# A change to a kernel

A Trainium2 kernel in raw Bass. Each change is traced through the code before it is run; then its result is given, and at the end why.

## The inputs

From the reference program:

~~~python
D_MODEL = 1024
BATCH = 1
SEQ = 256
DEPTH = 2
GRID_W = 64
CTX_LEN = 256
HEAD_DIM = 64
ROPE_THETA = 10000.0
Q_BLOCK = 128
MLA_HEADS = 8
MLA_Q_RANK = 256
MLA_KV_RANK = 128
MLA_NOPE = 64
MLA_ROPE = 32
MLA_V = 64
SWA_HEADS = 8
SWA_KV_HEADS = 2
SWA_GROUP = SWA_HEADS // SWA_KV_HEADS
WINDOW = 128
DIFF_HEADS = D_MODEL // (2 * HEAD_DIM)
D_FF = 2816
ALPHA = (2 * DEPTH) ** 0.25
BETA = (8 * DEPTH) ** -0.25
LN_EPS = 1e-5
RMS_EPS = 1e-6
NEG_INF = -1e30
N_EVEN = (DEPTH + 1) // 2
N_ODD = DEPTH // 2
EVEN_Q_SIZES = (MLA_Q_RANK, SWA_HEADS * HEAD_DIM)
EVEN_KV_SIZES = (MLA_KV_RANK, MLA_ROPE, SWA_KV_HEADS * HEAD_DIM, SWA_KV_HEADS * HEAD_DIM)
EVEN_Q_COLS = sum(EVEN_Q_SIZES)
EVEN_IN = EVEN_Q_COLS + sum(EVEN_KV_SIZES)
EVEN_OUT = MLA_HEADS * MLA_V + SWA_HEADS * HEAD_DIM
DIFF_QK_COLS = DIFF_HEADS * 2 * HEAD_DIM
ODD_IN = 3 * DIFF_QK_COLS
ODD_OUT = DIFF_HEADS * 2 * HEAD_DIM
DEPTH_2 = 1
D_MIX = 2 * D_MODEL
D_SSD = D_MIX // 2
D_SC = D_MIX - D_SSD
CHUNK = 128
def setup_inputs(seed=0):
    out = dict(first_inputs(seed))
    for name, value in second_inputs(seed + 1).items():
        if name != "x":
            out[name + "_2"] = value
    return out
def setup_inputs(seed=0):
    import zlib
    import numpy as np
    out = dict(_drawn_inputs(seed))
    spreads = {}
    factors = {'b_mod': 4.126,
     'ffn_conv_b': 6.977,
     'mla_q_norm': 8.0,
     'mla_w_qb': 3.184,
     'mla_kv_norm': 8.0,
     'swa_sink': 8.0,
     'diff_lam_q1': 3.116,
     'diff_lam_k2': 5.614,
     'diff_subln_g': 35.689,
     'sc_norm_2': 3.288,
     'norm_ffn_2': 2.896,
     'router_group_b_2': 33.216,
     'router_expert_b_2': 3.875,
     'norm_final_2': 22.785}
    for name, (base, spread) in spreads.items():
        noise = np.random.default_rng([zlib.crc32(name.encode()), seed]).standard_normal(out[name].shape)
        drawn = base * np.exp(spread * noise) if base else spread * noise
        out[name] = __import__('jax').numpy.asarray(drawn.astype(out[name].dtype))
    for name, factor in factors.items():
        out[name] = (out[name] * factor).astype(out[name].dtype)
    return out
~~~

## The kernel

This version passes the check below. Parts that the changes do not touch are left out, as marked.

~~~python
import math
from contextlib import ExitStack, nullcontext
import numpy as np
import concourse.bass as bass
from concourse import mybir
F32 = mybir.dt.float32
F32R = mybir.dt.float32r
ALU = mybir.AluOpType
ACT = mybir.ActivationFunctionType
AX = mybir.AxisListType
D = 1024
F = 2816
NF = F // 128
S = 256
NT = 272
# ... lines 16 to 21 left out
SLOTS = 3
SLOT = 2048
# ... lines 24 to 29 stand in the diff
TILES = (1, 0, 3, 2)
def vec_layout():
    at, n = {}, 0
# ... lines 33 to 41 left out
        at[name] = (n, cols)
# ... lines 43 to 45 left out
    at, n = {}, 0
# ... lines 47 to 52 left out
        at[name] = (n, cols)
# ... lines 54 to 74 left out
    at, n = const_layout()
# ... lines 76 to 118 left out
FIRST_TILES = ((0, 128, "kept.qa", 0), (128, 128, "kept.qa", 1), (256, 128, "kept.kv"), (320, 96, "kept.kr"),
               (416, 128, "kept.ks"), (544, 128, "kept.vs"))
FIRST = 672
def chunk_plan():
# ... lines 123 to 141 left out
    p += ffn_plan(1)
    p += [(("win", i), 2048) for i in range(24)]
# ... lines 144 to 152 stand in the diff
def ffn_plan(l):
    p = []
# ... lines 155 to 164 left out
def pack_k(w):
    k, m = w.shape
    return w.reshape(k // 128, 128, m).transpose(1, 0, 2).reshape(128, -1)
def host_chunk(x, key):
    kind = key[0]
# ... lines 170 to 202 left out
    if kind == "win":
        w = x["w_in_2"][0]
        bch = w[:, 3088:].reshape(D, 3, 8, 128).transpose(0, 2, 1, 3).reshape(D, 3072)
        i = key[1]
        return pack_k(w[:, 256 * i:256 * i + 256] if i < 12 else bch[:, 256 * (i - 12):256 * (i - 12) + 256])
    if kind == "wout":
        half, i = key[1:]
        return pack_k(x["w_out_2"][0][1024 * half:1024 * half + 1024, 256 * i:256 * i + 256])
    if kind in ("eg", "eu"):
# ... lines 212 to 218 stand in the diff
        for s in range(2):
            a[32 * j + s, 2 * j + s] = 1.0
# ... lines 221 to 230 left out
    at, n = vec_layout()
# ... lines 232 to 269 left out
    def up(self, name, *key):
        signal = name.split(".")[0]
        assert self.home.setdefault(signal, self.engine) == self.engine, name
        n = self.count[signal] = self.count.get(signal, 0) + 1
        assert self.value.setdefault((name,) + key, n) == n, (name, key)
        return (self.final[signal] if self.final else None), 1
    def at(self, name, *key):
        if not self.final:
            return None, 1
        return self.final[name.split(".")[0]], self.value[(name,) + key]
class Banks:
    def __init__(self):
        self.of = {}
        self.begin()
    def begin(self):
        self.order, self.freed = list(range(8)), {}
    def take(self, *key):
        self.of[key] = self.order.pop(0)
        return self.of[key], self.freed.get(self.of[key])
    def give(self, bank, *mark):
        self.order.append(bank)
        self.freed[bank] = mark
class Count:
    def step(self, *args, **kw):
        return self
    def If_ne(self, *args):
        return nullcontext()
# ... lines 297 to 300 left out
    dma_start = wait_ge = then_inc = reg_load = alloc_register = step
def build(nc, wts, xin, meta, vecs, conds, csts, out):
    vat, nv = vec_layout()
    cat, ncst = const_layout()
    plan = chunk_plan()
    index = {key: n for n, (key, _) in enumerate(plan)}
    with ExitStack() as ctx:
        sb = lambda name, shape: ctx.enter_context(nc.sbuf_tensor(name, shape, F32))
        sem = lambda name: ctx.enter_context(nc.semaphore(name))
        X = sb("X", [128, 8, 512])
        XF = X.rearrange("p a b -> p (a b)")
        base = nc.sbuf_base - 4 * 8 * 512
        mrow = sb("mrow", [128, 512])
        assert nc.sbuf_base == base + 4 * (8 * 512 + 512)
        late_x = nc.alloc_sbuf_tensor_at("late_x", [128, 4096 - 8 * NT + 512], F32, offset=base + 4 * 8 * NT)
        base = nc.sbuf_base
        ring = sb("ring", [128, SLOTS * SLOT])
        WH, WL = (ctx.enter_context(nc.sbuf_tensor(n, [128, SPLITS * SLOT], F32R)) for n in ("WH", "WL"))
        HH, HL = (ctx.enter_context(nc.sbuf_tensor(n, [128, 16 * NT], F32R)) for n in ("HH", "HL"))
        deep_size = (SLOTS + 2 * SPLITS) * SLOT + 32 * NT
        assert nc.sbuf_base == base + 4 * deep_size
        deep = nc.alloc_sbuf_tensor_at("deep", [128, deep_size], F32, offset=base)
# ... lines 323 to 328 stand in the diff
        vec = sb("vec", [128, nv])
        modv = [sb(f"modv{l}", [128, 48, 2]) for l in range(2)]
# ... lines 331 to 336 left out
        flag = ctx.enter_context(nc.sbuf_tensor("flag", [128, 1], mybir.dt.int32))
        sides = ctx.enter_context(nc.sbuf_tensor("sides", [128, 2 * NP], mybir.dt.int32))
        ps = ctx.enter_context(nc.psum_tensor("ps", [128, 8, 512], F32))
        s_w = [sem(f"s_w{i}") for i in range(SLOTS + 5)]
        s_v, s_c, s_m, s_cd, s_out, s_over = (
# ... lines 342 to 347 stand in the diff
        def V(name, i=0, n=1):
            return vec[:, vat[name][0] + i:vat[name][0] + i + n]
        def C(name, n=None):
            return cst[:, cat[name][0]:cat[name][0] + (n or cat[name][1])]
        def B(*key):
            return ps[:, banks.of[key], :]
# ... lines 354 to 384 left out
        turn, chunk_of_turn = [], []
# ... lines 386 to 400 left out
        def act_high(e, n, ahead=3):
# ... lines 402 to 409 left out
        def dve_low(e, n, ahead=2):
# ... lines 411 to 418 left out
        def weights(e, n):
# ... lines 420 to 424 left out
        def pe_warm(e, b, n, x):
            for _ in range(n):
                e.matmul(ps[:, b, :], x[:, 0:128], x[:, 0:512], start=True, stop=True)
# ... lines 428 to 431 left out
        def two_tiles(e, n, w, o, x, name, by_k, arrive=None):
            order = [(m, k) for k in range(8) for m in range(2)] if by_k else [(m, k) for m in range(2) for k in range(8)]
# ... lines 434 to 438 left out
                    t.then_inc(*(up("used", n) if m else up("tile", *name)))
# ... lines 440 to 448 left out
                        t.then_inc(*(up("used", cs[0]) if m else up("tile", *names[0])))
# ... lines 450 to 458 left out
                t.then_inc(*(up("used", cs[1]) if m else up("tile", *names[1])))
# ... lines 460 to 684 left out
        def pe_out_pair(e, key, src, arrive, n, tag):
            c = index[key + (0,)]
            bs = [bank(e, "out", key, m) for m in range(2)]
# ... lines 688 to 690 left out
        def pe_out(e, key, nk, src, arrive, n, mt_per, l, tag, mean=True, pair=False):
# ... lines 692 to 706 left out
                    t.then_inc(*(up("used", c) if m == mt_per - 1 else up("tile", *key, j)))
# ... lines 708 to 736 left out
        def act_out(e, key, mt_per, tag=None):
# ... lines 738 to 751 left out
                    e.wait_ge(*(at("used", c) if m == mt_per - 1 else at("tile", *key, j)))
# ... lines 753 to 773 left out
        def pe_ffn(e, F_):
            l, n = F_.l, F_.n
            H = parts(8, n)
            for half in range(2):
                if half == 0:
                    bs = [(bank(e, "gate", l, f), bank(e, "up", l, f)) for f in range(2)]
# ... lines 780 to 849 left out
                    e.tensor_tensor(F_.SG[:, z, :], F_.SG[:, z, :], B("up", l, f)[:, 0:n],
                                    ALU.mult).then_inc(*up("gated", l, f))
# ... lines 852 to 923 left out
        def pe_inputs(e):
# ... lines 925 to 927 left out
            bs = [bank(e, *name) for _, _, *name in FIRST_TILES]
# ... lines 929 to 975 left out
        def pe_tiles(e, c, tiles, ends=True, n=512):
# ... lines 977 to 982 left out
                t.then_inc(*(up("used", c) if ends and x == len(tiles) - 1 else up("tile", *name)))
# ... lines 984 to 1030 left out
            done = [at("used", index["abk", 3]) if name[0] == "kept.vs" else at("tile", *name) for _, _, *name in FIRST_TILES]
# ... lines 1032 to 1219 left out
        def pe_scores(e, j):
            kind, p, lat, qt = UNITS[j]
            bs = [bank(e, "scores", j, s) for s in range(2)]
# ... lines 1223 to 1391 left out
                    t.then_inc(*(up("used", n) if c else up("tile", "vd", i)))
# ... lines 1393 to 1414 left out
                    act_keep(e, Kd[:, h, :], 128, ("kept.kd", h), at("used", c) if m else at("tile", "kept.kd", h))
# ... lines 1416 to 1421 left out
                    e.wait_ge(*(at("used", n) if c else at("tile", "vd", i)))
# ... lines 1423 to 1429 left out
                    act_keep(e, Qd[:, h, :], 128, ("kept.qd", h), at("used", c) if m else at("tile", "kept.qd", h), 256)
# ... lines 1431 to 1700 left out
            t.then_inc(*(up("used", c) if m else up("tile", *name)))
        def win_done(f):
            c = index["win", f // 2]
            return at("used", c) if f % 2 else at("tile", "win", f)
        def pe_win(e):
            bank(e, "stat", "mix")
            bs = [[bank(e, "win", 2 * i + m) for m in range(2)] for i in range(2)]
# ... lines 1708 to 2009 left out
        def pe_head_out(e, h):
# ... lines 2011 to 2014 left out
            pair = (h - 1, h)
# ... lines 2016 to 2147 left out
                    t.then_inc(*(up("used", c) if m else up("tile", "wout", half, i)))
# ... lines 2149 to 2191 left out
        def act_wout(e):
            for half in (1, 0):
                for i in range(4):
                    act_high(e, index["wout", half, i])
                    if half:
                        if i == 0:
                            act_last_tiles(e)
                        for x in (2 * i, 2 * i + 1):
                            e.wait_ge(*at("ys_unit", x))
                            e.activation(YP[0][:, x, :], YS[:, x, :], ACT.Copy).then_inc(*up("ys_high", x))
# ... lines 2202 to 2205 left out
        def dve_wout(e):
            for half in (1, 0):
                for i in range(4):
# ... lines 2209 to 2212 left out
                    for m in range(2):
                        j = 2 * i + m
                        e.wait_ge(*(at("used", c) if m else at("tile", "wout", half, i)))
                        e.tensor_tensor(R[:, j, :], R[:, j, :], B("wout", half, j)[:, 0:NT],
                                        ALU.add).then_inc(*up("mixed", half, j))
# ... lines 2218 to 2226 left out
        UT = tuple(PARTS[:, a:a + 3072].rearrange("p (c f) -> p c f", c=3) for a in (0, 3072))
        SLOTP = PARTS[:, 6144:7680].rearrange("p (z c s) -> p z c s", z=2, c=3)
        PF = SLOTP.bitcast(F32)
# ... lines 2230 to 2237 stand in the diff
            a = tail[:, top[0]:top[0] + n]
            top[0] += n
# ... lines 2240 to 2245 left out
        UM, HT2 = late(8, NT), late(512)
# ... lines 2247 to 2250 left out
        masks, place, past = late(64), late(3, 16), late(3, 16)
        mask = masks[:, 0:48].rearrange("p (c x) -> p c x", c=3)
        slot_at, slot_b, pair_weight = late(3, 8), late(3, 8), late(3, 8)
        limit, more, CW = late(16), late(16), late(8)
        gm, ex, gs, w1, w2, group_ranked = (col[:, i, :] for i in range(6))
        SGE = deep[:, 13 * SLOT:13 * SLOT + 512]
        OTHER = deep[:, 12 * SLOT:13 * SLOT], late_x[:, 0:SLOT]
        UB8 = {"mix": UB, "ffn": UM}
        over_g = arena[:, 0:4 * NT].rearrange("p (a b) -> p a b", a=4)
# ... lines 2260 to 2262 left out
        def over(a, n=4):
# ... lines 2264 to 2271 left out
        def dve_route(e):
# ... lines 2273 to 2285 left out
            e.tensor_reduce(gm, gl, AX.X, ALU.max).then_inc(*up("route", "group", 0))
            e.tensor_reduce(m1, el, AX.X, ALU.max).then_inc(*up("route", "first", 0))
            e.wait_ge(*at("route", "group", 0))
            e.tensor_tensor(gh, gl, over(gm), ALU.is_equal).then_inc(*up("route", "group", 1))
            e.wait_ge(*at("route", "first", 0))
            e.tensor_tensor(h1, el, over_experts(m1), ALU.is_equal).then_inc(*up("route", "first", 1))
            e.wait_ge(*at("route", "group", 1))
            e.tensor_tensor(gh, gh, rank, ALU.mult).then_inc(*up("route", "group", 2))
            e.wait_ge(*at("route", "first", 1))
            e.tensor_tensor(h1, h1, ranks, ALU.mult).then_inc(*up("route", "first", 2))
            e.wait_ge(*at("route", "group", 2))
            e.tensor_reduce(group_ranked, gh, AX.X, ALU.max).then_inc(*up("route", "group", 3))
            e.wait_ge(*at("route", "first", 2))
            e.tensor_reduce(ranked, h1, AX.X, ALU.max).then_inc(*up("route", "first", 3))
            e.wait_ge(*at("route", "group", 3))
            e.tensor_tensor(gh, gh, over(group_ranked), ALU.is_equal).then_inc(*up("route", "group", 4))
            e.wait_ge(*at("route", "first", 3))
            e.tensor_tensor(h1, h1, over_experts(ranked), ALU.is_equal).then_inc(*up("route", "first", 4))
# ... lines 2304 to 2306 left out
            e.scalar_tensor_tensor(out=rest, in0=h1, scalar=-3e38, in1=el, op0=ALU.mult, op1=ALU.add).then_inc(*up("route", "rest"))
            e.wait_ge(*at("route", "rest"))
            e.tensor_reduce(m2, rest, AX.X, ALU.max).then_inc(*up("route", "second", 0))
            e.wait_ge(*at("route", "second", 0))
            e.tensor_tensor(h2, rest, over_experts(m2), ALU.is_equal).then_inc(*up("route", "second", 1))
            e.wait_ge(*at("route", "second", 1))
            e.tensor_tensor(h2, h2, ranks, ALU.mult).then_inc(*up("route", "second", 2))
            e.wait_ge(*at("route", "second", 2))
            e.tensor_reduce(ranked, h2, AX.X, ALU.max).then_inc(*up("route", "second", 3))
            e.wait_ge(*at("route", "second", 3))
            e.tensor_tensor(h2, h2, over_experts(ranked), ALU.is_equal).then_inc(*up("route", "second", 4))
            e.wait_ge(*at("route", "second", 4))
            e.tensor_tensor(rest, h1, h2, ALU.add).then_inc(*up("route", "both"))
            e.wait_ge(*at("route", "both"))
            dve_by_pair(e, mask, rest).then_inc(*up("route", "mask"))
        def dve_places(e):
            e.wait_ge(*at("route", "mask"))
            e.wait_ge(*at("gather.counts"))
# ... lines 2325 to 2327 left out
            e.tensor_scalar(more[:, 8:16], b[:, 48:56], 64.0, 32.0, ALU.is_gt, ALU.mult).then_inc(*up("route", "places"))
# ... lines 2329 to 2338 left out
            e.tensor_tensor(slot_b, slot_b, place[:, :, 8:16], ALU.add).then_inc(*up("route", "second_slot"))
            e.wait_ge(*at("route", "second_slot"))
            e.tensor_tensor(slot_at, slot_at, slot_b, ALU.add).then_inc(*up("route", "slot"))
            e.tensor_scalar(sides[:, 0:NP], b[:, 48:56], 32.0, float(SLOT), ALU.is_le, ALU.mult)
            e.tensor_scalar(sides[:, NP:2 * NP], b[:, 48:56], 64.0, float(SLOT), ALU.is_le, ALU.mult).then_inc(*up("route", "sides"))
            e.wait_ge(*at("route", "slot"))
        def dve_slots(e, q):
            if q >= 2:
                e.wait_ge(*at("gather.turn", 2 * q - 3))
# ... lines 2348 to 2354 stand in the diff
            e.wait_ge(*at("flag.limit"))
            e.tensor_tensor(more, b[:, 48:64], limit, ALU.subtract).then_inc(*up("flag.past"))
            e.wait_ge(*at("flag.past"))
            e.tensor_reduce(small[:, 0:1], more, AX.X, ALU.max).then_inc(*up("flag.most"))
            e.wait_ge(*at("flag.most"))
            e.tensor_scalar(flag[:, :], small[:, 0:1], 0.0, None, ALU.is_gt).then_inc(*up("flag"))
        def dve_weights(e):
            gl = lg[:, :, 0:4]
            e.tensor_tensor(ew, gl, over(gm), ALU.subtract).then_inc(*up("route", "group_gap"))
            e.tensor_tensor(m2, m2, m1, ALU.subtract).then_inc(*up("route", "gaps"))
            e.wait_ge(*at("route", "gaps"))
            e.tensor_tensor(m2, m2, gh, ALU.mult).then_inc(*up("route", "chosen_gap"))
            e.wait_ge(*at("route", "chosen_gap"))
            e.tensor_reduce(ex, m2, AX.X, ALU.add).then_inc(*up("route", "gap"))
            e.wait_ge(*at("route_exp.group"))
            e.tensor_reduce(gs, ew, AX.X, ALU.add).then_inc(*up("route", "group_sum"))
            e.wait_ge(*at("route", "group_sum"))
            e.wait_ge(*at("route_exp.gap"))
            e.scalar_tensor_tensor(out=w1, in0=ex, scalar=1.0, in1=gs, op0=ALU.add, op1=ALU.mult).then_inc(*up("route", "whole"))
# ... lines 2374 to 2376 left out
            e.tensor_tensor(w2, ex, w1, ALU.mult).then_inc(*up("route", "w2"))
# ... lines 2378 to 2380 left out
            e.tensor_tensor(flat[0], flat[0], over(w1, 16), ALU.mult).then_inc(*up("route", "scaled"))
            e.wait_ge(*at("route", "scaled"))
            e.tensor_tensor(rest, h1, h2, ALU.add).then_inc(*up("route", "weights"))
            e.wait_ge(*at("route", "weights"))
# ... lines 2385 to 2390 left out
        def pe_ut(e, c):
            o = TOFF[c]
            for a in range(2):
                b = bank(e, "gather.ut", c, a)
                for k in range(4):
                    t = e.transpose(ps[:, b, 128 * k:128 * k + 128], UM[:, 4 * a + k, o:o + 128], ident)
# ... lines 2397 to 2403 stand in the diff
                t = e.matmul(ps[:, b, 16 * c:64], C("ones"), masks[:, 0:64 - 16 * c], start=False, stop=c == 3)
            t.then_inc(*up("gather.counts"))
            banks.give(b, "flag.past")
        def pe_gather(e, q):
# ... lines 2408 to 2438 stand in the diff
            for p in (2 * q, 2 * q + 1):
                for c in range(3):
# ... lines 2441 to 2472 stand in the diff
            for c in range(3):
                for a in range(2):
                    e.wait_ge(*at("gather.ut", c, a))
                    e.activation(UT[0][:, c, 512 * a:512 * a + 512], B("gather.ut", c, a),
# ... lines 2477 to 2488 stand in the diff
                                ALU.subtract).then_inc(*up("ut_low", c, a))
# ... lines 2490 to 2527 stand in the diff
            return r
        def pe_pair_in(e, kind, p):
            b = bank(e, kind, p)
            for i in range(2):
                q = chunk_step(kind, p, i)
                e.wait_ge(*chunks_landed(q))
                e.wait_ge(*at("other", q))
# ... lines 2535 to 2541 stand in the diff
        def pe_pair_turn(e, p):
            b = bank(e, "expert_turn", p)
# ... lines 2544 to 2547 left out
            banks.give(b, "ht", p)
# ... lines 2549 to 2564 stand in the diff
                for n in range(2):
                    banks.give(bs[n], "y_low", p, n)
        def pe_scatter(e, p):
            for j in range(8):
                b = bank(e, "scatter", p, j)
# ... lines 2570 to 2585 stand in the diff
                if p > 1:
                    pe_scatter(e, p - 2)
                if p == 0:
# ... lines 2589 to 2608 stand in the diff
            pe_scatter(e, NP - 1)
        def act_silu(e, p):
            e.wait_ge(*at("used.pair", chunk_step("eg", p, 1)))
            if p:
                e.wait_ge(*at("expert_turn", p - 1))
            e.activation(SGE, B("eg", p), ACT.Silu).then_inc(*up("expert_silu", p))
        def act_y(e, p):
            if p:
                e.wait_ge(*at("scatter", p - 1, 7))
            for n in range(2):
                e.wait_ge(*(at("tile", "ey") if p == NP - 1 and n == 0 else at("used.pair", chunk_step("ed", p, 1))))
# ... lines 2620 to 2646 stand in the diff
        def dve_pair_turn(e, p):
            e.wait_ge(*at("expert_turn", p))
            if p:
                e.wait_ge(*at("used.pair", chunk_step("ed", p - 1, 1)))
            e.tensor_copy(HT2, B("expert_turn", p)).then_inc(*up("ht", p))
        def dve_up(e, p):
# ... lines 2653 to 2659 stand in the diff
            for n in range(2):
# ... lines 2661 to 2667 left out
        def dve_experts(e):
            for p in range(NP):
                if p:
                    dve_pair_turn(e, p - 1)
                if p > 1:
# ... lines 2673 to 2697 stand in the diff
            b, freed = over_banks.take(*key)
# ... lines 2699 to 2701 left out
        def routing_column(x):
            return x if x < NP else NP + partner(x)
        def pe_over(e):
            over_banks.order = [b for b in range(8) if b not in (banks.of["ey", NP - 1, 0], banks.of["ey", NP - 1, 1])]
            e.wait_ge(*at("added", NP - 2, 7))
            e.wait_ge(*at("over_added.comb"))
            for x in range(NE):
# ... lines 2709 to 2715 left out
                for y, kind in enumerate(("eg", "eu")):
                    e.wait_ge(s_over, 32 * (3 * x + y + 1))
                    for m in range(4):
                        b = over_bank(e, kind, x, m)
                        for k in range(8):
                            t = e.matmul(ps[:, b, 0:NT], deep[:, 512 * k + 128 * m:512 * k + 128 * m + 128], UM[:, k, :],
# ... lines 2722 to 2725 left out
                for j in range(8):
                    b = over_bank(e, "ed", x, j)
# ... lines 2728 to 2735 stand in the diff
        def act_over(e):
            e.wait_ge(*at("used.pair", chunk_step("ed", NP - 1, 1)))
            for x in range(NE):
                for m in range(4):
                    e.wait_ge(*at("over_out.in", "eg", x, m))
                    if x and m == 0:
                        e.wait_ge(*at("over_out", x - 1, 7))
                    e.activation(over_g[:, m, :], O("eg", x, m)[:, 0:NT], ACT.Silu).then_inc(*up("over_silu", x, m))
            e.wait_ge(*at("over_added", NE - 1, 7))
        def dve_over(e):
            e.wait_ge(*at("used.pair", chunk_step("ed", NP - 1, 1)))
# ... lines 2747 to 2755 left out
            for x in range(NE):
# ... lines 2757 to 2759 left out
                for m in range(4):
                    e.wait_ge(*at("over_silu", x, m))
                    e.tensor_tensor(over_g[:, m, :], over_g[:, m, :], over_c, ALU.mult).then_inc(*up("over_added.weighed", x, m))
                    e.wait_ge(*at("over_added.weighed", x, m))
                    e.wait_ge(*at("over_out.in", "eu", x, m))
                    e.tensor_tensor(over_g[:, m, :], over_g[:, m, :], O("eu", x, m)[:, 0:NT],
                                    ALU.mult).then_inc(*up("over_added.h", x, m))
                for j in range(8):
                    e.wait_ge(*at("over_out", x, j))
                    e.tensor_tensor(R[:, j, :], R[:, j, :], O("ed", x, j)[:, 0:NT], ALU.add).then_inc(*up("over_added", x, j))
            e.wait_ge(*at("over_added", NE - 1, 7))
        def sp_over(e):
            for x in range(NE):
                for y, kind in enumerate(("eg", "eu", "ed")):
                    if y:
                        e.wait_ge(*at("over_out.in", ("eg", "eu")[y - 1], x, 3))
                    elif x:
                        e.wait_ge(*at("over_out", x - 1, 7))
                    else:
                        e.wait_ge(*at("used.pair", chunk_step("ed", NP - 1, 1)))
                    for i in range(2):
                        m = index[kind, x, i]
                        src = wts[int(offs[m]):int(offs[m + 1])].rearrange("(p c) -> p c", p=128)
# ... lines 2783 to 2806 left out
        def scalar_program(e):
# ... lines 2808 to 2828 left out
            for j in range(8):
                e.wait_ge(*at("added", NP - 1, j))
# ... lines 2831 to 2856 left out
        offs = np.cumsum([0] + [128 * c for _, c in plan])
        whole_free = {("kvb", 0): ("key_tile", 3), ("qb", 0): ("query_tile", 3), ("qb", 1): ("query_tile", 7),
                      ("kvb", 1): ("key_tile", 7)}
        def slot_free(m):
            key = plan[m][0]
            if key[0] in ("mod", "modc"):
# ... lines 2863 to 2871 stand in the diff
                return at("used", [m for m in chunk_of_turn if turn[m] % SPLITS == (place - SLOTS) % SPLITS][-1])
            return at("used", index["wout", 0, 3])
        def sync_program(e):
            for n, (key, c) in enumerate(plan):
# ... lines 2876 to 2885 stand in the diff
                    e.wait_ge(*slot_free(before[-1]))
                e.dma_start(raw(n), src).then_inc(s_w[slot_of[n]], 16)
                if key[0] == "modc" and key[1] % 2 == 0:
                    i = key[1] // 2
                    e.dma_start(XF[:, 1024 * i:1024 * i + 1024], xin[:, 1024 * i:1024 * i + 1024]).then_inc(s_x[i], 16)
# ... lines 2891 to 2896 stand in the diff
                e.wait_ge(*at("normed", "fin", z - 1))
# ... lines 2898 to 2910 left out
        for engine, program in (("PE", tensor_program), ("ACT", scalar_program), ("DVE", vector_program),
                                ("SP", sync_program)):
            run(engine, program, Count())
        marks.final = {name: sem(name) for name in marks.home}
# ... lines 2915 to 2929 left out
            run("PE", tensor_program, e)
def kernel(**inputs):
# ... lines 2932 to 2948 left out
    args = [nc.dram_tensor(k, v.shape, F32, kind="ExternalInput").ap() for k, v in arrays.items()]
# ... lines 2950 to 2954 left out
~~~

## The check

Each version is built for the chip and then run in the instruction-level simulator with its race detector on. The run must end, and the outputs must be finite and agree with the reference within bounds. A version can fail by a data race, a semaphore race, a deadlock, NaN or inf, wrong values, a read of memory that it has not written, or a refusal by the build. The simulator fills memory that was never written with NaN and refuses most reads of bytes that still belong to an earlier tile.

## Change 1, to the kernel above

~~~diff
--- before.py
+++ after.py
@@ -24,6 +24,7 @@
 SPLITS = 3
 ARENA = 16800
 TAIL = 14912
+AHEAD = 8768
 HALF = NF // 2
 NP = NE // 2
 DOUBLES = 6
@@ -144,9 +145,11 @@
     p += [(("wout", half, i), 2048) for half in (1, 0) for i in range(4)]
     for e in range(NP + 1):
         if e < NP:
-            p += [((kind, x, i), 2048) for kind in ("eg", "eu") for i in range(2) for x in (e, partner(e))]
+            p += [(("eg", x, i), 2048) for i in range(2) for x in (e, partner(e))]
         if e:
             p += [(("ed", x, i), 2048) for i in range(2) for x in (e - 1, partner(e - 1))]
+        if e < NP:
+            p += [(("eu", x, i), 2048) for i in range(2) for x in (e, partner(e))]
     return p
 def partner(p):
     return 4 * (3 - p // 4) + p % 4
@@ -212,7 +215,8 @@
         w = x["expert_w_gate_2" if kind == "eg" else "expert_w_up_2"][0, key[1]]
         return pack_k(w[512 * key[2]:512 * key[2] + 512])
     if kind == "ed":
-        return pack_k(x["expert_w_down_2"][0, key[1]][256 * key[2]:256 * key[2] + 256])
+        w = x["expert_w_down_2"][0, key[1]][256 * key[2]:256 * key[2] + 256]
+        return w.reshape(2, 128, 2, 512).transpose(1, 2, 0, 3).reshape(128, -1)
 def mod_rows():
     a = np.zeros((128, 8), np.float32)
     for j in range(4):
@@ -323,6 +327,7 @@
         base = nc.sbuf_base
         arena = sb("arena", [128, ARENA])
         PARTS = nc.alloc_sbuf_tensor_at("parts", [128, 2 * HALF * 512], F32R, offset=base)
+        ahead = nc.alloc_sbuf_tensor_at("ahead", [128, 2 * SLOT], F32, offset=base + 4 * AHEAD)
         assert nc.sbuf_base == base + 4 * ARENA
         cst = sb("cst", [128, ncst])
         tail = nc.alloc_sbuf_tensor_at("tail", [128, ARENA - TAIL + cat["ident"][0]], F32, offset=base + 4 * TAIL)
@@ -342,6 +347,7 @@
             sem(n) for n in ("s_v", "s_c", "s_m", "s_cd", "s_out", "s_over"))
         s_x = [sem(f"s_x{i}") for i in range(4)]
         s_e = [sem(f"s_e{i}") for i in range(DOUBLES)]
+        s_first, s_last = sem("s_first"), [sem(f"s_last{i}") for i in range(2)]
         VEC, CST, META, COND = (s_v, 16), (s_c, 16), (s_m, 16), (s_cd, 16)
         marks, banks, over_banks, chosen = Marks(), Banks(), Banks(), {}
         up, at = marks.up, marks.at
@@ -2230,8 +2236,9 @@
         PT = PARTS[:, 7680:7680 + 4 * NT].rearrange("p (g t) -> p g t", g=4)
         Y = PARTS[:, 8768:9792], PARTS[:, 9792:10816]
         FILL = HL[:, 16 * NT - 512:16 * NT]
+        LAST = ("ed", NP - 1, 1)
         XG = arena[:, 10816:14912].rearrange("p (z k s) -> p z k s", z=2, k=8)
-        RSTD = arena[:, 10816:10816 + NT]
+        RSTD = arena[:, 12864:12864 + NT]
         top[0] = 0
         def late(*shape):
             n = int(np.prod(shape))
@@ -2348,7 +2355,7 @@
             e.tensor_tensor(SLOTP[:, q % 2, :, :].rearrange("p c (g s) -> p c g s", g=2),
                             C("slot").unsqueeze(1).unsqueeze(1).to_broadcast([128, 3, 2, 128]),
                             slot_at[:, :, 2 * q:2 * q + 2].unsqueeze(3).to_broadcast([128, 3, 2, 128]),
-                            ALU.is_equal).then_inc(*up("slots", q))
+                            ALU.is_equal).then_inc(*up("route.slots", q))
         def dve_limits(e):
             b = B("gather.counts")
             e.tensor_scalar(limit[:, 8:16], limit[:, 0:8], -1.0, 128.0, ALU.mult, ALU.add).then_inc(*up("flag.limit"))
@@ -2397,7 +2404,7 @@
                 t.then_inc(*up("gather.ut", c, a))
         def pe_counts(e):
             b = bank(e, "gather.counts")
-            pe_warm(e, b, 3, FILL)
+            pe_warm(e, b, 9, FILL)
             e.wait_ge(*at("route", "mask"))
             e.matmul(ps[:, b, 0:64], C("tri"), masks, start=True, stop=False)
             for c in range(1, 4):
@@ -2408,31 +2415,41 @@
             bs = [bank(e, "gather", q, j) for j in range(2)]
             if q == 0:
                 pe_warm(e, bs[0], 9, FILL)
-            e.wait_ge(*at("slots", q))
-            for j in range(4):
+            e.wait_ge(*at("route.slots", q))
+            if q == 0:
+                for k, p in ((0, 0), (2, 0), (0, 1), (1, 0), (1, 1), (2, 1), (3, 0), (3, 1)):
+                    for c in (1, 2, 0):
+                        e.wait_ge(*at("ut_low" if p else "ut_high", c, 0))
+                        t = pe_gather_block(e, q, bs[k // 2], k, p, c)
+                    if p and k % 2:
+                        t.then_inc(*up("gather", q, k // 2))
+                for b, j in zip(bs, range(2)):
+                    banks.give(b, *gathered_by(q, j))
+            for j in range(2 if q == 0 else 0, 4):
                 b = bs[j] if j < 2 else bank(e, "gather", q, j)
                 for k in (2 * j, 2 * j + 1):
-                    o = ps[:, b, 256 * (k % 2):256 * (k % 2) + 256]
-                    for i, (p, c) in enumerate(((0, 0), (0, 1), (0, 2), (1, 1), (1, 2), (1, 0))):
-                        if q == k == 0:
-                            if i == 4:
-                                pe_warm(e, bs[1], 6, FILL)
-                            e.wait_ge(*at("ut_low" if p else "ut_high", c, 1))
-                        t = e.matmul(o, UT[p][:, c, 128 * k:128 * k + 128], SLOTP[:, q % 2, c, :], start=i == 0, stop=i == 5)
+                    for p in range(2):
+                        for c in (1, 2, 0):
+                            if q == 0:
+                                e.wait_ge(*at("ut_low" if p else "ut_high", c, 1))
+                            t = pe_gather_block(e, q, b, k, p, c)
                 t.then_inc(*up("gather", q, j))
                 banks.give(b, *gathered_by(q, j))
+        def pe_gather_block(e, q, b, k, p, c):
+            return e.matmul(ps[:, b, 256 * (k % 2):256 * (k % 2) + 256], UT[p][:, c, 128 * k:128 * k + 128],
+                            SLOTP[:, q % 2, c, :], start=(p, c) == (0, 1), stop=(p, c) == (1, 0))
         def gathered_by(q, j):
-            return "xg_dve" if j % 2 else "xg_act", q, j
+            return "gathered_dve.xg" if j % 2 else "gathered_act.xg", q, j
         def xg_copy(q, j):
-            return XG[:, q % 2, 2 * j:2 * j + 2, :], B("gather", q, j).rearrange("p (k s) -> p k s", k=2)
+            return XG[:, 1 - q % 2, 2 * j:2 * j + 2, :], B("gather", q, j).rearrange("p (k s) -> p k s", k=2)
         def act_xg(e, q):
             for j in (0, 2):
                 e.wait_ge(*at("gather", q, j))
-                e.activation(*xg_copy(q, j), ACT.Copy).then_inc(*up("xg_act", q, j))
+                e.activation(*xg_copy(q, j), ACT.Copy).then_inc(*up("gathered_act.xg", q, j))
         def dve_xg(e, q):
             for j in (1, 3):
                 e.wait_ge(*at("gather", q, j))
-                e.tensor_copy(*xg_copy(q, j)).then_inc(*up("xg_dve", q, j))
+                e.tensor_copy(*xg_copy(q, j)).then_inc(*up("gathered_dve.xg", q, j))
         def pe_slot_weights(e, q):
             b = bank(e, "gather.weights", q)
             e.wait_ge(*at("route.pair_weight"))
@@ -2441,32 +2458,32 @@
                     t = e.matmul(ps[:, b, p % 2:p % 2 + 1], PF[:, q % 2, c, 128 * (p % 2):128 * (p % 2) + 128],
                                  pair_weight[:, c, p:p + 1], start=c == 0, stop=c == 2)
             t.then_inc(*up("gather.weights", q))
-            banks.give(b, "slot_weights", q)
+            banks.give(b, "gathered_dve.weights", q)
         def pe_turn_slots(e, p):
             b = bank(e, "gather.turn", p)
+            e.wait_ge(*at("route.slots", p // 2))
             for c in range(3):
                 o = TOFF[c]
                 t = e.transpose(ps[:, b, o:o + 128], PF[:, p // 2 % 2, c, 128 * (p % 2):128 * (p % 2) + 128], ident)
             t.then_inc(*up("gather.turn", p))
-            banks.give(b, "pt", p)
+            banks.give(b, "gathered_act.pt", p)
         def dve_slot_weights(e, q):
             e.wait_ge(*at("gather.weights", q))
-            e.tensor_copy(CW[:, 2 * q:2 * q + 2], B("gather.weights", q)[:, 0:2]).then_inc(*up("slot_weights", q))
+            e.tensor_copy(CW[:, 2 * q:2 * q + 2], B("gather.weights", q)[:, 0:2]).then_inc(*up("gathered_dve.weights", q))
         def act_pt(e, p):
             e.wait_ge(*at("gather.turn", p))
             if p >= 4:
                 e.wait_ge(*at("scatter", p - 4, 7))
-            e.activation(PT[:, p % 4, :], B("gather.turn", p)[:, 0:NT], ACT.Copy).then_inc(*up("pt", p))
+            e.activation(PT[:, p % 4, :], B("gather.turn", p)[:, 0:NT], ACT.Copy).then_inc(*up("gathered_act.pt", p))
         def pe_routing(e):
             pe_by_token(e, "ffn", "rw", 20, "ffn", banks.of["tokens", "ffn"])
             pe_ut(e, 0)
             pe_token_turn(e, "ffn", 20, RSTD)
             pe_ut(e, 1)
             pe_ut(e, 2)
+            for c, a in LOW_ORDER:
+                banks.give(banks.of["gather.ut", c, a], "ut_low", c, a)
             pe_counts(e)
-            for c in (1, 2, 0):
-                for a in range(2):
-                    banks.give(banks.of["gather.ut", c, a], "ut_low", c, a)
             pe_gather(e, 0)
         def act_routing(e):
             e.activation(small[:, 126:127], EPS6, ACT.Exp)
@@ -2477,12 +2494,13 @@
                                  ACT.Copy).then_inc(*up("ut_high", c, a))
             chosen["act"] = e.alloc_register("side_act")
             act_other(e, "eg", 0, 0)
+            act_xg(e, 0)
             act_other(e, "eg", 0, 1)
-            act_xg(e, 0)
             act_route(e, "group", "group_gap", ew)
             act_route(e, "gap", "gap", ex)
-        def dve_ut_low(e, c):
-            for a in range(2):
+        LOW_ORDER = ((1, 0), (1, 1), (2, 0), (0, 0), (2, 1), (0, 1))
+        def dve_ut_low(e, blocks):
+            for c, a in blocks:
                 h = slice(512 * a, 512 * a + 512)
                 e.wait_ge(*at("ut_high", c, a))
                 e.tensor_tensor(UT[1][:, c, h], B("gather.ut", c, a), UT[0][:, c, h].bitcast(F32),
@@ -2490,38 +2508,48 @@
         def dve_routing(e):
             dve_token_row(e, "ffn", 20, RSTD)
             dve_route(e)
-            dve_ut_low(e, 1)
+            dve_ut_low(e, LOW_ORDER[:2])
             dve_places(e)
             dve_slots(e, 0)
-            dve_ut_low(e, 2)
-            dve_ut_low(e, 0)
+            dve_ut_low(e, LOW_ORDER[2:])
+            dve_xg(e, 0)
             dve_limits(e)
-            dve_xg(e, 0)
             dve_weights(e)
             dve_slots(e, 1)
         def chunk_step(kind, p, i):
             return (index[kind, p, i] - first_expert) // 2
+        def chunk_place(q):
+            return (deep, 2 * SLOT * ((q - 1) % DOUBLES)) if q else (ahead, 0)
         def chunks_landed(q):
-            return s_e[q % DOUBLES], 32 * (q // DOUBLES + 1)
+            return (s_e[(q - 1) % DOUBLES], 32 * ((q - 1) // DOUBLES + 1)) if q else (s_first, 32)
         def act_other(e, kind, p, i):
             q = chunk_step(kind, p, i)
             if (kind, i) == ("eg", 0):
                 e.wait_ge(*at("route", "sides"))
                 e.load(chosen["act"], sides[0:1, NP + p:NP + p + 1])
                 chosen["act", p] = e.snap(chosen["act"], min_val=0, max_val=SLOT)
+            v = chosen["act", p]
+            m, a = chunk_place(q)
+            if (kind, p, i) == LAST:
+                e.wait_ge(*at("used.pair", q - 2))
+                for n in range(2):
+                    e.wait_ge(s_last[n], 32)
+                    e.activation(OTHER[q % 2][:, 1024 * n:1024 * n + 1024], m[:, bass.ds(v + a + 1024 * n, 1024)],
+                                 ACT.Copy).then_inc(*up("other", q, n))
+                return
             e.wait_ge(*chunks_landed(q))
             if q >= 2:
                 e.wait_ge(*at("used.pair", q - 2))
-            v = chosen["act", p]
-            e.activation(OTHER[q % 2], deep[:, bass.ds(v + 2 * SLOT * (q % DOUBLES), SLOT)], ACT.Copy).then_inc(*up("other", q))
+            e.activation(OTHER[q % 2], m[:, bass.ds(v + a, SLOT)], ACT.Copy).then_inc(*up("other", q))
         def pe_side(e, p):
             e.wait_ge(*at("route", "sides"))
             e.load(chosen["pe"], sides[0:1, p:p + 1])
             chosen["pe", p] = e.snap(chosen["pe"], min_val=0, max_val=SLOT)
         def pe_four(e, o, x, p, q, s, start, stop):
-            a = 2 * SLOT * (q % DOUBLES) + s
-            tiles = ((1, deep[:, a:a + 512]), (2, deep[:, a + SLOT:a + SLOT + 512]), (3, OTHER[q % 2][:, s:s + 512]),
-                     (0, deep[:, bass.ds(chosen["pe", p] + a, 512)]))
+            m, a = chunk_place(q)
+            a += s
+            tiles = ((1, m[:, a:a + 512]), (2, m[:, a + SLOT:a + SLOT + 512]), (3, OTHER[q % 2][:, s:s + 512]),
+                     (0, m[:, bass.ds(chosen["pe", p] + a, 512)]))
             for t, w in tiles:
                 c = slice(32 * t, 32 * t + 32)
                 r = e.matmul(o[c, :], x[:, c], w, start=start, stop=stop)
@@ -2535,7 +2563,7 @@
                 for k in range(4 * i, 4 * i + 4):
                     if kind == "eg" and p % 2 == 0 and k % 2 == 0:
                         e.wait_ge(*at(*gathered_by(p // 2, k // 2)))
-                    x = XG[:, p // 2 % 2, k, 128 * (p % 2):128 * (p % 2) + 128]
+                    x = XG[:, 1 - p // 2 % 2, k, 128 * (p % 2):128 * (p % 2) + 128]
                     t = pe_four(e, ps[:, b, :], x, p, q, 512 * (k - 4 * i), k == 0, k == 7)
                 t.then_inc(*up("used.pair", q))
             banks.give(b, "expert_silu" if kind == "eg" else "expert_h", p)
@@ -2549,16 +2577,19 @@
         def pe_pair_out(e, p, i):
             bs = [banks.of["ey", p, n] if i else bank(e, "ey", p, n) for n in range(2)]
             q = chunk_step("ed", p, i)
-            e.wait_ge(*chunks_landed(q))
-            e.wait_ge(*at("other", q))
+            last = ("ed", p, i) == LAST
+            if not last:
+                e.wait_ge(*chunks_landed(q))
+                e.wait_ge(*at("other", q))
             if i == 0:
                 e.wait_ge(*at("ht", p))
-            by_half = p == NP - 1 and i
-            order = [(k, n) for n in range(2) for k in (2 * i, 2 * i + 1)] if by_half else \
-                    [(k, n) for k in (2 * i, 2 * i + 1) for n in range(2)]
-            for k, n in order:
-                t = pe_four(e, ps[:, bs[n], :], HT2[:, 128 * k:128 * k + 128], p, q, 1024 * (k - 2 * i) + 512 * n, k == 0, k == 3)
-                if by_half and (k, n) == (3, 0):
+            for n in range(2):
+                if last:
+                    e.wait_ge(s_last[n], 32)
+                    e.wait_ge(*at("other", q, n))
+                for k in (2 * i, 2 * i + 1):
+                    t = pe_four(e, ps[:, bs[n], :], HT2[:, 128 * k:128 * k + 128], p, q, 1024 * n + 512 * (k - 2 * i), k == 0, k == 3)
+                if last and n == 0:
                     t.then_inc(*up("tile", "ey"))
             t.then_inc(*up("used.pair", q))
             if i:
@@ -2570,16 +2601,15 @@
                 if j % 4 == 0:
                     e.wait_ge(*at("y_low", p, j // 4))
                 if j == 0:
-                    e.wait_ge(*at("pt", p))
+                    e.wait_ge(*at("gathered_act.pt", p))
                 for h in range(2):
                     t = e.matmul(ps[:, b, 0:NT], Y[h][:, 128 * j:128 * j + 128], PT[:, p % 4, :], start=h == 0, stop=h == 1)
                 t.then_inc(*up("scatter", p, j))
                 banks.give(b, "added", p, j)
         def pe_experts(e):
             chosen["pe"] = e.alloc_register("side_pe")
+            pe_side(e, 0)
             for p in range(NP):
-                if p == 0:
-                    pe_side(e, p)
                 pe_pair_in(e, "eg", p)
                 if p:
                     pe_pair_turn(e, p - 1)
@@ -2589,20 +2619,21 @@
                     pe_slot_weights(e, 0)
                     pe_turn_slots(e, 0)
                     pe_turn_slots(e, 1)
-                if p % 2 == 0 and p + 2 < NP:
-                    pe_gather(e, p // 2 + 1)
-                    pe_slot_weights(e, p // 2 + 1)
+                if p % 2 and p + 1 < NP:
+                    pe_gather(e, (p + 1) // 2)
+                    pe_slot_weights(e, (p + 1) // 2)
                 if p + 2 < NP:
                     pe_turn_slots(e, p + 2)
-                pe_pair_in(e, "eu", p)
                 if p:
                     pe_pair_out(e, p - 1, 0)
                     pe_pair_out(e, p - 1, 1)
+                pe_pair_in(e, "eu", p)
                 if p + 1 < NP:
                     pe_side(e, p + 1)
             pe_pair_turn(e, NP - 1)
+            flag_load(e, "pe")
+            pe_scatter(e, NP - 2)
             pe_pair_out(e, NP - 1, 0)
-            pe_scatter(e, NP - 2)
             pe_pair_out(e, NP - 1, 1)
             with over_capacity(e, "pe"):
                 pe_over(e)
@@ -2620,27 +2651,29 @@
                 e.activation(Y[0][:, 512 * n:512 * n + 512], B("ey", p, n), ACT.Copy).then_inc(*up("y_high", p, n))
         def act_experts(e):
             for p in range(NP):
-                act_other(e, "eu", p, 0)
+                if p:
+                    act_other(e, "ed", p - 1, 0)
+                else:
+                    act_other(e, "eu", 0, 0)
                 act_silu(e, p)
-                act_other(e, "eu", p, 1)
                 if p == 0:
                     act_pt(e, 0)
                     act_pt(e, 1)
-                if p % 2 == 0 and p + 2 < NP:
-                    act_xg(e, p // 2 + 1)
+                if p % 2 and p + 1 < NP:
+                    act_xg(e, (p + 1) // 2)
                 if p + 2 < NP:
                     act_pt(e, p + 2)
                 if p:
-                    act_other(e, "ed", p - 1, 0)
                     act_other(e, "ed", p - 1, 1)
+                    act_other(e, "eu", p, 0)
+                    act_y(e, p - 1)
+                act_other(e, "eu", p, 1)
                 if p + 1 < NP:
                     act_other(e, "eg", p + 1, 0)
                     act_other(e, "eg", p + 1, 1)
-                else:
-                    act_other(e, "ed", p, 0)
-                    act_other(e, "ed", p, 1)
-                if p:
-                    act_y(e, p - 1)
+            flag_load(e, "act")
+            act_other(e, "ed", NP - 1, 0)
+            act_other(e, "ed", NP - 1, 1)
             with over_capacity(e, "act"):
                 act_over(e)
             act_y(e, NP - 1)
@@ -2653,7 +2686,7 @@
             e.wait_ge(*at("expert_silu", p))
             e.wait_ge(*at("used.pair", chunk_step("eu", p, 1)))
             if p % 2 == 0:
-                e.wait_ge(*at("slot_weights", p // 2))
+                e.wait_ge(*at("gathered_dve.weights", p // 2))
             e.scalar_tensor_tensor(out=SGE, in0=SGE, scalar=CW[:, p:p + 1], in1=B("eu", p), op0=ALU.mult,
                                    op1=ALU.mult).then_inc(*up("expert_h", p))
         def dve_y(e, p):
@@ -2673,25 +2706,28 @@
                     dve_scatter(e, p - 2)
                 if p == 0:
                     dve_slot_weights(e, 0)
-                if p % 2 == 0 and p + 2 < NP:
-                    dve_xg(e, p // 2 + 1)
-                    dve_slot_weights(e, p // 2 + 1)
-                    if p + 4 < NP:
-                        dve_slots(e, p // 2 + 2)
-                dve_up(e, p)
+                if p % 2 and p + 1 < NP:
+                    q = (p + 1) // 2
+                    dve_xg(e, q)
+                    dve_slot_weights(e, q)
+                    if 2 * q + 2 < NP:
+                        dve_slots(e, q + 1)
                 if p:
                     dve_y(e, p - 1)
+                dve_up(e, p)
+            flag_load(e, "dve")
             dve_pair_turn(e, NP - 1)
             dve_scatter(e, NP - 2)
             with over_capacity(e, "dve"):
                 dve_over(e)
             dve_y(e, NP - 1)
             dve_scatter(e, NP - 1)
+        def flag_load(e, name):
+            chosen["over", name] = e.alloc_register("over_" + name)
+            e.wait_ge(*at("flag"))
+            e.reg_load(chosen["over", name], flag[0:1, 0:1])
         def over_capacity(e, name):
-            r = e.alloc_register("over_" + name)
-            e.wait_ge(*at("flag"))
-            e.reg_load(r, flag[0:1, 0:1])
-            return e.If_ne(r, 0)
+            return e.If_ne(chosen["over", name], 0)
         def O(*key):
             return ps[:, over_banks.of[key], :]
         def over_bank(e, *key):
@@ -2728,8 +2764,8 @@
                     for k in range(4):
                         if j == 0:
                             e.wait_ge(*at("over_added.h", x, k))
-                        t = e.matmul(ps[:, b, 0:NT], deep[:, 1024 * k + 128 * j:1024 * k + 128 * j + 128], over_g[:, k, :],
-                                     start=k == 0, stop=k == 3)
+                        a = 1024 * (2 * (k // 2) + j // 4) + 512 * (k % 2) + 128 * (j % 4)
+                        t = e.matmul(ps[:, b, 0:NT], deep[:, a:a + 128], over_g[:, k, :], start=k == 0, stop=k == 3)
                     t.then_inc(*up("over_out", x, j))
                     over_banks.give(b, "over_added", x, j)
             e.wait_ge(*at("over_added", NE - 1, 7))
@@ -2863,9 +2899,11 @@
                 return at("used", m)
             return at(*whole_free[key]) if whole[m] else at("low", m)
         def double_free(q, side):
-            place = 2 * (q % DOUBLES) + side
-            if q >= DOUBLES:
+            if q == 0:
+                return at("used", index["wout", 1, 0])
+            if q > DOUBLES:
                 return at("used.pair", q - DOUBLES)
+            place = 2 * (q - 1) + side
             if place < SLOTS:
                 return slot_free([m for m in range(first_expert) if slot_of[m] == place][-1])
             if place < SLOTS + 2 * SPLITS:
@@ -2876,10 +2914,18 @@
                 src = wts[int(offs[n]):int(offs[n + 1])].rearrange("(p c) -> p c", p=128)
                 if n >= first_expert:
                     q, side = divmod(n - first_expert, 2)
-                    if q < DOUBLES or side == 0:
+                    if q <= DOUBLES or side == 0:
                         e.wait_ge(*double_free(q, side))
-                    a = 2 * SLOT * (q % DOUBLES) + SLOT * side
-                    e.dma_start(deep[:, a:a + SLOT], src).then_inc(s_e[q % DOUBLES], 16)
+                    place, a = chunk_place(q)
+                    a += SLOT * side
+                    if key == LAST:
+                        pair = [wts[int(offs[m]):int(offs[m + 1])].rearrange("(p c) -> p c", p=128) for m in (n, n + 1)]
+                        for h in range(2):
+                            for z in range(2):
+                                o = a + SLOT * z + 1024 * h
+                                e.dma_start(place[:, o:o + 1024], pair[z][:, 1024 * h:1024 * h + 1024]).then_inc(s_last[h], 16)
+                    elif n < len(plan) - 1:
+                        e.dma_start(place[:, a:a + SLOT], src).then_inc(s_e[(q - 1) % DOUBLES] if q else s_first, 16)
                     continue
                 before = [m for m in range(n) if slot_of[m] == slot_of[n]]
                 if before:
@@ -2891,6 +2937,7 @@
                 if key == ("modc", 7):
                     e.dma_start(vec[:, :], vecs).then_inc(s_v, 16)
                     e.dma_start(cst[:, :], csts).then_inc(s_c, 16)
+            flag_load(e, "sp")
             with over_capacity(e, "sp"):
                 sp_over(e)
             for a, z in ((0, 4), (4, 7), (7, 8)):
~~~

### Trace

1. The diff in order.
 - `AHEAD = 8768`; the plan becomes eg(e), ed(e-1), eu(e).
 - Host "ed" layout is split by 512-column half.
 - `ahead`, 2*SLOT words, aliases the arena; new semaphores `s_first` and `s_last[2]`.
 - `RSTD` moves to 12864; XG's half becomes `1 - q % 2`.
 - Marks are renamed `route.slots`, `gathered_act.*`, `gathered_dve.*`.
 - Warm-up goes from 3 to 9 matmuls; gather 0 is reordered, and `LOW_ORDER` is new.
 - `chunk_place`, `chunks_landed` and `double_free` shift by one step; the last ed pair lands in halves.
 - The PE, ACT and DVE expert loops are reordered, `flag_load` is split off, and `pe_over` gets a new column formula.

2. Plan. NP = 8 since `limit` and `more` are 16 wide. Steps: eg0 = 0,1; eu0 = 2,3; eg1 = 4,5; ed0 = 6,7; eu1 = 8,9; eg2 = 10,11; ed1 = 12,13; and at the end ed7 = 46,47. PE issues eg0, eu0, eg1, ed0, eu1, the same order. The last two entries are ("ed",7,1) and its partner ("ed",11,1), so `LAST` loads both and `n < len(plan) - 1` skips exactly the second.

3. Host ed layout. `reshape(2,128,2,512).transpose(1,2,0,3)` gives, per partition, [n][k][512]. PE reads `1024 * n + 512 * (k - 2 * i)`, which is that. In `pe_over`, k=3, j=5 gives 1024*(2+1)+512+128 = 3712. Chunk 1 starts at 2048, n=1 adds 1024, k%2 adds 512 and column 1 adds 128: also 3712.

4. Places. Steps 1..6 take deep doubles 0..5, words up to 24576. OTHER[0] is 24576..26624 and SGE is 26624..27136, and deep_size is 9*2048+8704 = 27136. Step 7 reuses double 0 and waits on used.pair 1, since `q > DOUBLES`. For q=6, place is 10 or 11, past SLOTS + 2*SPLITS = 9, so the wait is wout(0,3). Step 47 has double 46%6 = 4, previously step 41, and `double_free(47, 0)` waits on 41. Does ACT's read of the old bytes escape? PE waits on `other` q before used.pair q, so it is covered.

5. Counts. `s_first` gets 2*16 = 32, waited at 32. `s_e[(q-1)%6]` for q=7 is waited at 64, and its increments can only follow used.pair 1, after 32 was reached. `s_last[h]` gets one DMA per side, 32, and both readers wait for 32. The Trainium skill's DMA page says only the full count means landed; each wait asks for the full count of both sides.

6. `ahead` is arena 8768..12864. It covers Y (8768..10816) and XG half z=0 (10816..12864). XG for q=0 uses z=1, 12864..14912, and so misses it. XG q=1 is written after `gather(1, j)`, which PE issues after eg(1), after it finished reading step 0; the PSUM page says matmuls complete in program order. ACT's own read of `ahead` ended before PE passed `other` 0. Y is written by act_y(0) after used.pair 7. Old RSTD at 10816 would collide with the early DMA; it now sits in z=1, whose writers wait on gather(0, j), issued after `pe_token_turn` read RSTD.

7. Is the DMA into `ahead` free of earlier users? It waits on `used` wout(1,0). What the mixer kept in arena 8768..12864 (YS and YP may matter, as ACT copies YS during half 1) is in left-out lines. The printed lines do not decide it.

8. XG reuse: q=2 (p=3) writes z=1, last read by eu(1), earlier on PE. q=3 (p=5) writes z=0, last read by eu(3). SLOTP: slots(2) waits on turn(1) and slots(3) on turn(3), each issued after gather and weights of the replaced q. turn(2) at p=0 needs slots(1), now covered by `at("route.slots", p // 2)`; turn(4) at p=2 needs slots(2), made by DVE at p=1.

9. Gather 0. Bank 0 order: k0 p0, k0 p1, k1 p0, k1 p1. Bank 1: k2 p0, k2 p1, k3 p0, k3 p1. Does a start clear bits of an open group? k0 stops at (1,0) before k1 starts, likewise k2 before k3, and k2 interleaves with k0 in another bank. By the skill's PSUM page a start clears its own bank's bits, not data, so finished sums stand. Increments fall after (1,1) and (3,1). Columns 0..511 need only a=0 parts, which are waited on; j=2,3 wait on a=1.

10. PSUM banks. UT banks are now given before counts is taken, but a give appends and a take pops the front, so counts still takes an earlier free bank. If the left-out lines leave only the counts bank free ahead of the UT banks, Gather 0 first gets the (1,0) and (1,1) banks, whose `ut_low` DVE makes before `dve_places`; j=2,3 then get (2,0) and (0,0), made after `dve_slots(0)`. The counts bank returns on `flag.past`, now after `dve_xg(0)`; its next taker comes after gather 0 in the rotation, so no cycle.

11. Rotation at p=1: eg1, turn0, four gathers, weights1, turn-slots3, ey pair, eu1. Eight takes back from the first gather is eg0 (expert_silu 0), from turn-slots3 it is eu0 (expert_h 0), from the first ey it is eg1 (silu 1), from eu1 a gather bank. At p=2, the seventh scatter needs silu(2): ACT reaches it after `other` 12, which wants used.pair 10, already issued. The eighth needs ht(1), first on DVE at p=2.

12. Deadlock, ACT p=1: other 6 (used 4), silu(1) (used 5, turn 0), xg(1), pt(3), other 7 (used 5), other 8 (used 6), y(0) (used 7), other 9 (used 7), other 10 (used 8), other 11 (used 9). PE used 6 wants ht(0), from DVE's first action. DVE's y(0) precedes up(1), and PE's ed0 precedes eu1. act_pt(4) at p=2 wants scatter(0,7), issued before turn-slots 4. Every wait points backwards.

13. End. PE: turn 7, scatter(6), ed7. y_low(6) comes from DVE p=7. ACT: other 46 (used 44), other 47 by halves (used 45), then y(7). PE's n=0 increments `tile ey` after k=3 of bank 0; act_y waits on that. The ey banks are excluded from `over_banks`.

14. Registers and bounds. `flag_load` allocates one register per engine as before, and the If reads it. ACT's last slice starts at most at 16384+2048+1024 with length 1024, inside deep; in `ahead` at most 2048+2048 = 4096, exact. `chosen["pe", p - 1]` is a snapped value, so loading the next side leaves it intact.

15. Marks: each `gathered_act`, `gathered_dve` and `route` name is raised on one engine. `other` with keys (47,0) and (47,1) matches PE's waits, and no reader asks for plain (47). Hand-made semaphores: two groups added, several mark signals merged away.

16. Weighing: no printed line fails. The riskiest new access is the early DMA into `ahead`, closed towards later tenants by step 6 and towards earlier ones by the wout(1,0) wait, whose sufficiency rests on left-out lines. The forecast is that the version passes, with a data race there as the main doubt.

Verdict before the run: it passes the check (chance of passing: 77 in 100).

### Result

The version passed the check. It also gave the right result on a Trainium2 chip.

## Why change 1 passed

A near version failed with a data race:

~~~text
RaceCondition: Single-core race (core 0)
READ(parts_51) without proper synchronization with prior op WRITE(parts_51) which is DVE instruction #1344, but this READ is only synchronized with DVE instructions through #1343.
Prior Instruction I-6270 : DVE TensorTensor out=[dt.float32r@parts_51_set+6912:[[11264, 128], [1, 768]]] in=[dt.float32@cst_set+2566:[[2790, 128], [0, 3], [0, 2], [1, 128]], dt.float32@tail_53_set+3180:[[3424, 128], [8, 3], [1, 2], [0, 128]]] op=AluOpType.is_equal  update:S[route]++1
[cut]
~~~

From that version to this one:

~~~diff
--- before.py
+++ after.py
@@ -2462,4 +2462,5 @@
         def pe_turn_slots(e, p):
             b = bank(e, "gather.turn", p)
+            e.wait_ge(*at("route.slots", p // 2))
             for c in range(3):
                 o = TOFF[c]
~~~

The easiest place to break is `SLOTP`, now that `pe_gather(e, (p + 1) // 2)` has moved from p = 0 to p = 1. Before the change, p = 0 issued gather 1, whose `e.wait_ge(*at("slots", q))` for q = 1 also protected the following `pe_turn_slots(e, p + 2)`. Now slot turn 2 is issued at p = 0 with no gather 1 ahead of it. It reads `PF[:, p // 2 % 2, c, ...]`, half 1, which `dve_slots(e, 1)` writes last in `dve_routing`. The line that orders them is `e.wait_ge(*at("route.slots", p // 2))` in `pe_turn_slots`.

The near version lacks only that line. Its message names a DVE `is_equal` write at parts+6912, which is 6144 + 768, half 1 of `SLOTP`, raising `S[route]`. The read is covered only through DVE #1343, one short of #1344. The message does not print the reader. It is likely slot turn 2's transpose, since the PE's last DVE wait there is likely `route.pair_weight`. Turns 4 and 6 at p = 2 and p = 4 lost their same-iteration gather in the same way, though gathers 2 and 3 now come only at p = 3 and p = 5. The rule comes from the message: the reader's wait must reach the writing DVE instruction itself.

The trace in hindsight. The forecast was right. Step 8 decided it: "turn(2) at p=0 needs slots(1), now covered by" the new wait, and it also recounted turn 4 against slots(2), made at p = 1. Step 10's "Gather 0 first gets the (1,0) and (1,1) banks" rests on the free list after left-out lines. Step 7 left open whether wout(1,0) frees words 8768..12864 from earlier users; the simulator run ended without a race there, and the chip's result was right. Step 16 called the DMA into `ahead` the riskiest access, while the near run faulted at the read that step 8 had closed.

To carry over. When a block that waits for a producer moves to a later iteration, list the other readers behind it on the same engine that relied on its wait, and check that each now waits for the write of its own buffer half.
